# A change to a kernel

A Trainium2 kernel in raw Bass. Each change is traced through the code before it is run; then its result is given, and at the end why.

## The inputs

From the reference program:

~~~python
D_MODEL = 1024
BATCH = 1
SEQ = 128
DEPTH = 2
DEC_BATCH = 1
DEC_SEQ = 512
PAST_LEN = 256
GRID_W = 64
Q_BLOCK = 128
ROPE_THETA = 10000.0
EPS = 1e-6
N_MOD = 6
HEAD_DIM = 64
MIX_W = D_MODEL
MLA_HEADS = 6
MLA_NOPE = 32
MLA_ROPE = 32
MLA_V = 64
KV_RANK = 128
GQA_HEADS = 6
GQA_KV_HEADS = 2
GQA_GROUP = GQA_HEADS // GQA_KV_HEADS
DIFF_HEADS = 4
DIFF_QK = 32
DIFF_V = 64
MLA_W = MLA_HEADS * MLA_V
GQA_W = GQA_HEADS * HEAD_DIM
DIFF_W = DIFF_HEADS * DIFF_V
IN_SIZES = (MLA_HEADS * (MLA_NOPE + MLA_ROPE), KV_RANK, MLA_ROPE,
            GQA_HEADS * HEAD_DIM, GQA_KV_HEADS * HEAD_DIM, GQA_KV_HEADS * HEAD_DIM,
            DIFF_HEADS * 2 * DIFF_QK, DIFF_HEADS * 2 * DIFF_QK, DIFF_HEADS * DIFF_V)
IN_COLS = sum(IN_SIZES)
N_GROUPS = 4
EXPERTS_PER_GROUP = 4
N_EXPERTS = N_GROUPS * EXPERTS_PER_GROUP
TOP_K = 2
D_FF_EXPERT = 256
kernel_name = 'hybrid_diffusion_prefix_trunk_step'
~~~

The reference program's inputs, by name, type and shape:

~~~text
x_prompt: float32 [1, 128, 1024]
x_sample: float32 [1, 512, 1024]
c: float32 [1, 1024]
cache_mla_ckv: float32 [1, 2, 256, 128]
cache_mla_krope: float32 [1, 2, 256, 32]
cache_gqa_k: float32 [1, 2, 256, 2, 64]
cache_gqa_v: float32 [1, 2, 256, 2, 64]
cache_diff_k: float32 [1, 2, 256, 4, 2, 32]
cache_diff_v: float32 [1, 2, 256, 4, 64]
c_ctx: float32 [1024]
norm1_g: float32 [2, 1024]
norm2_g: float32 [2, 1024]
w_mod: float32 [2, 1024, 6144]
b_mod: float32 [2, 6144]
w_in: float32 [2, 1024, 1952]
mla_kv_norm_g: float32 [2, 128]
mla_w_uk: float32 [2, 128, 6, 32]
mla_w_uv: float32 [2, 128, 6, 64]
gqa_q_norm_g: float32 [2, 64]
gqa_k_norm_g: float32 [2, 64]
diff_lambda: float32 [2, 4, 32]
diff_norm_g: float32 [2, 64]
w_out: float32 [2, 1024, 1024]
moe_w_group: float32 [2, 1024, 4]
moe_b_group: float32 [2, 4]
moe_w_router: float32 [2, 1024, 16]
moe_b_router: float32 [2, 16]
moe_w_gate: float32 [2, 16, 1024, 256]
moe_w_up: float32 [2, 16, 1024, 256]
moe_w_down: float32 [2, 16, 256, 1024]
final_norm_g: float32 [1024]
~~~

## The kernel

This version passes the check below. Parts that the changes do not touch are left out, as marked.

~~~python
from contextlib import ExitStack, nullcontext
import numpy as np
import concourse.bass as bass
from concourse import mybir
F32 = mybir.dt.float32
I32 = mybir.dt.int32
ALU = mybir.AluOpType
ACT = mybir.ActivationFunctionType
AX = mybir.AxisListType
P = 128
D = 1024
KC = D // P
DEPTH = 2
T_CTX, T_LAT, PAST = 128, 512, 256
NT = (T_CTX + T_LAT) // P
# ... lines 16 to 19 left out
HM, HG, GKV, GJ, HD = 6, 6, 2, 3, 4
FF = 256
NE, NGRP, EPG = 16, 4, 4
BLK = [(0, 512), (512, 928), (928, 1440), (1440, 1952)]
N_PAIR = 2 * NT * P
# ... lines 25 to 31 stand in the diff
KEYS = NU * P
N_PR = 10
N_U = 8
# ... lines 35 to 49 left out
RING = 4
N_MOD = 12
MOD_FIRST = 4
# ... lines 53 to 69 left out
def trunk(nc, a, o):
    def scratch(name, shape, dt=F32):
        return nc.dram_tensor(name, shape, dt).ap()
    mod_rows = scratch("mod_rows", (DEPTH, 2, 6 * D))
# ... lines 74 to 76 left out
    with ctx:
        def sb(name, cols, dt=F32):
            return ctx.enter_context(nc.sbuf_tensor(name, [P, cols], dt))
        def sem(name):
            return ctx.enter_context(nc.semaphore(name))
        x = sb("x", NT * D)
        hT_region = sb("hT_region", KC * NT * P)
        ring = sb("ring", RING * 4096)
        arena = sb("arena", 6 * KEYS + NU * 768 + NT * D)
        qT = sb("qT", 2 * D)
        work = sb("work", 3072)
        k_tok = sb("k_tok", 2 * 640)
        ckvT = sb("ckvT", P)
        ident = sb("ident", P)
        ones = sb("ones", P)
        tri = sb("tri", P)
        rope = sb("rope", NT * 96)
# ... lines 94 to 96 left out
        df_col = sb("df_col", 1)
        sel64 = sb("sel64", 2)
# ... lines 99 to 104 stand in the diff
        wuv = sb("wuv", 384)
        cond = sb("cond", KC * 2)
        cond_e = sb("cond_e", KC * 2)
        silu_c = sb("silu_c", KC * 2)
        modrow = sb("modrow", 2 * 512)
# ... lines 110 to 112 left out
        sums = sb("sums", 2 * MAPS)
# ... lines 114 to 123 left out
        rout_w = sb("rout_w", 2 * NT)
# ... lines 125 to 129 left out
        ps = ctx.enter_context(nc.psum_tensor("ps", [P, 8, 512], F32))
        x_t = [x[:, t * D:(t + 1) * D] for t in range(NT)]
        hT = hT_region[:].rearrange("p (c n) -> p c n", c=KC)
        slot = [ring[:, s * 4096:(s + 1) * 4096] for s in range(RING)]
        kT = arena[:, 0:6 * KEYS].rearrange("p (j n) -> p j n", j=6)
        V0 = 6 * KEYS
        V = arena[:, V0:V0 + NU * 768].rearrange("p (u n) -> p u n", u=NU)
# ... lines 137 to 154 stand in the diff
        pr = [[ring[:, 3 * 4096 + 768 * (2 * s + k):3 * 4096 + 768 * (2 * s + k + 1)] for k in range(2)]
              for s in range(2)] + [[ring[:, 4 * 4096 - 1024:4 * 4096 - 256], q_tok[0][:, 0:768]]]
        prT = [work[:, 1536 * s:1536 * (s + 1)] for s in range(2)]
        dbuf = modrow[:, 0:768]
        dctx = ckvT[:]
        sq = modrow[:, 768:1024]
# ... lines 161 to 173 left out
        lam = small[:, 90:91]
        neglam = small[:, 91:92]
# ... lines 176 to 184 stand in the diff
        silu_v = silu_c[:].rearrange("p (k c) -> p k c", k=2)
        w_landed = [sem(f"w_landed{s}") for s in range(RING)]
        wgu_landed = [[sem(f"wgu_landed{l}_{s}") for s in range(RING)] for l in range(DEPTH)]
        wd_landed = [[sem(f"wd_landed{l}_{s}") for s in range(2)] for l in range(DEPTH)]
        s_setup_dma = sem("s_setup_dma")
        s_small = sem("s_small")
# ... lines 191 to 201 stand in the diff
        s_yin = [sem(f"s_yin{t}") for t in range(NT)]
        s_fill = sem("s_fill")
        s_final = sem("s_final")
        c_const = sem("c_const")
        c_cond = sem("c_cond")
        c_e = sem("c_e")
        x_ready = sem("x_ready")
        mod_done = sem("mod_done")
        mod_evac = sem("mod_evac")
        a1_ready = sem("a1_ready")
# ... lines 212 to 215 left out
        hT_evac = sem("hT_evac")
# ... lines 217 to 226 left out
        qt_done = sem("qt_done")
        qt_evac_d = sem("qt_evac_d")
        qt_evac_a = sem("qt_evac_a")
        s_done = sem("s_done")
# ... lines 231 to 235 left out
        pv_done = sem("pv_done")
# ... lines 237 to 253 left out
        h2T_evac_a = sem("h2T_evac_a")
# ... lines 255 to 276 left out
        y1_ready = sem("y1_ready")
# ... lines 278 to 280 left out
        f_out = sem("f_out")
        NP = NT * N_PR
        NS = 2 * NP
        NUT = NT * N_U
# ... lines 285 to 287 left out
        def row_b(v, n, parts=P):
            return v.unsqueeze(0).to_broadcast([parts, n])
        def key_norm_rows(pool, l, t, rsqrt):
            pool.wait_ge(ss9_ready, l * NT + t + 1)
            rsqrt(rs9, ss9, 9).then_inc(rs9_ready, 1)
            if t == 0:
# ... lines 294 to 296 left out
                for dst, src in (
# ... lines 298 to 303 left out
                    pool.dma_start(dst, src).then_inc(s_ctxout, 16)
# ... lines 305 to 340 left out
        def _(sp):
            for k, src in enumerate((a["c_ctx"], a["c"][0])):
                sp.dma_start(cond[:, k * KC:(k + 1) * KC], src.rearrange("(p c) -> p c", c=KC)).then_inc(s_cond, 16)
            def slot_free(g):
                uk, ul, ui, _ = USES[USE_BEFORE[g]]
                if uk == "mod":
                    sp.wait_ge(mod_done, ul * N_MOD + ui + 1)
                elif uk == "in":
                    sp.wait_ge(z_done, ul * 4 * NT + 4 * (NT - 1) + ui + 1)
                    if ui == 3:
                        sp.wait_ge(pv_done, (ul + 1) * NUT)
                elif uk == "out":
                    sp.wait_ge(wo_done, ul * 15 + 3 * (NT - 1) + ui + 1)
                elif USES[g][0] == "moe":
                    sp.wait_ge(gu_done[ul], ui + 1)
                else:
                    for tile in range(ui % RING, ui + 1, RING):
                        if tile >= MIN_ET - RING:
                            with if_used(sp, tile):
                                sp.wait_ge(gu_done[ul], tile + 1)
            def tile_expert(l, i):
                return sp.snap(l * NE + sp.value_load(experts_i[0:1, i:i + 1], min_val=0, max_val=NE - 1))
            def down_weights(l, i):
                with if_used(sp, i):
                    if i >= 2:
                        sp.wait_ge(dn_done[l], i - 1)
                    else:
                        sp.wait_ge(wo_done, l * 15 + 15)
# ... lines 369 to 371 left out
            for g, (kind, l, i, at) in enumerate(USES):
                if kind == "moe" and i == 0:
                    load_tiles_used(sp, l)
                if kind == "moe" and i == 1:
                    sp.wait_ge(s_hg[l][0], 16)
                to = slot[at]
                if kind == "moe":
                    with if_used(sp, i):
                        slot_free(g)
                        dst = to.rearrange("p (c k n) -> p c k n", c=KC, k=2)
                        e = tile_expert(l, i)
                        for k, name in enumerate(("moe_w_gate", "moe_w_up")):
                            sp.dma_start(dst[:, :, k, :],
# ... lines 385 to 387 left out
                        down_weights(l, i - 1)
# ... lines 389 to 394 stand in the diff
                    c0, c1 = WO_COLS[i]
                    wo, dst = a["w_out"][l], to[:, 0:KC * (c1 - c0)].rearrange("p (c n) -> p c n", c=KC)
                    for rows, p0, c_ in ((wo[0:384], 0, 0), (wo[384:576], 0, 3), (wo[576:768], 64, 3),
# ... lines 398 to 400 left out
                        sp.dma_start(dst[p0:p0 + np_, c_:c_ + nc_, :],
                                     rows.rearrange("(c p) n -> p c n", p=np_)[:, :, c0:c1]
                                     ).then_inc(w_landed[at], 16)
                    continue
                name, (c0, c1) = {"mod": ("w_mod", (i * 512, (i + 1) * 512)), "in": ("w_in", BLK[min(i, 3)])}[kind]
                sp.dma_start(to[:, 0:KC * (c1 - c0)].rearrange("p (c n) -> p c n", c=KC),
                             a[name][l].rearrange("(p c) n -> p c n", c=KC)[:, :, c0:c1]
                             ).then_inc(w_landed[at], 16)
        @block.gpsimd
        def _(pool):
            dma = pool.dma_start
# ... lines 412 to 441 left out
            pool.drain()
# ... lines 443 to 456 stand in the diff
                roots[0] += 1
                pool.wait_ge(eps_in, roots[0])
                return pool.tensor_tensor(out, v, negh[:, 0:n], ALU.pow)
            def mod_store(l, j):
# ... lines 461 to 477 stand in the diff
                    (df_col[0:64, :], a["diff_norm_g"][l].unsqueeze(1)),
# ... lines 479 to 509 stand in the diff
                    ).then_inc(s_vcache, 16)
# ... lines 511 to 526 stand in the diff
                    if t >= 1:
                        key_norm_rows(pool, l, t - 1, rsqrt)
                key_norm_rows(pool, l, NT - 1, rsqrt)
                if l == 0:
                    dma(y_rows[MIN_ET * P:, :].rearrange("(i p) n -> p i n", p=P),
                        x_t[0].unsqueeze(1).to_broadcast([P, N_ET - MIN_ET, D])).then_inc(s_fill, 16)
                def squares(t):
                    pool.wait_ge(o_evac, l * 2 * NT + 2 * t + 2)
                    if t >= 1:
                        pool.wait_ge(ms_done, l * NT + t)
                    pool.tensor_tensor(sq.rearrange("p (c n) -> p c n", c=2), oT[:, 6:8, t * P:(t + 1) * P],
                                       oT[:, 6:8, t * P:(t + 1) * P], ALU.mult).then_inc(sq_ready, 1)
                def factors(t):
                    n = 2 * (l * NT + t)
                    pool.wait_ge(ms_used, l * NT + t + 1)
                    pool.tensor_tensor(msv[:], msv[:], rec1[:], ALU.mult).then_inc(p_fac, 1)
                    pool.wait_ge(p_fac, n + 1)
                    rsqrt(msv[:], msv[:], 4).then_inc(p_fac, 1)
                    pool.wait_ge(p_fac, n + 2)
# ... lines 546 to 577 stand in the diff
                if l == 0:
                    pool.wait_ge(s_fill, 16)
                def y_store(i):
                    with if_used(pool, i):
                        pool.wait_ge(y_evac_d[l], i + 1)
                        pool.wait_ge(y_evac_a[l], i + 1)
                        dma(y_rows[i * P:(i + 1) * P, :], y_out[i % 2]).then_inc(s_yout[l][i % 2], 16)
                load_tiles_used(pool, l)
                for i in range(N_ET):
                    with if_used(pool, i):
# ... lines 588 to 593 left out
                            in_offset=bass.IndirectOffsetOnAxis(ap=idx[:, i:i + 1], axis=0)
# ... lines 595 to 604 stand in the diff
                    y_store(i)
# ... lines 606 to 608 left out
                for t in range(NT):
                    for k in range(2):
                        pool.indirect_dma_start(
                            out=y_in[t][k], out_offset=None, in_=y_rows,
                            in_offset=bass.IndirectOffsetOnAxis(ap=slots_i[:, k * NT + t:k * NT + t + 1], axis=0)
                        ).then_inc(s_yin[t], 16)
                if l + 1 < DEPTH:
                    norm1_root(l + 1, 0)
                    norm1_root(l + 1, 1)
                    value_loads(l + 1)
            def y_leaves(t):
# ... lines 620 to 626 stand in the diff
                if t >= 1:
                    y_leaves(t - 1)
            y_leaves(NT - 1)
            pool.wait_ge(s_final, 16 * (NT + 1))
            pool.wait_ge(s_ctxout, DEPTH * 96)
        @block.scalar
        def _(act):
            act.wait_ge(s_cond, 32)
# ... lines 635 to 660 stand in the diff
            for l in range(DEPTH):
                def hT_copy(t):
                    act.wait_ge(hT_done, l * 2 * NT + 2 * t + 2)
                    act.wait_ge(a1_ready, l + 1)
                    for q in range(4):
                        c = 4 + q
                        k = min(t, 1)
                        last = act.activation(hT[:, c, t * P:(t + 1) * P], ps[:, 7, q * P:(q + 1) * P],
                                              ACT.Identity, bias=mod_c[:, 0, k, c:c + 1],
                                              scale=mod_c[:, 1, k, c:c + 1])
                    last.then_inc(hT_evac, 1)
# ... lines 672 to 687 left out
                def key_copies_b(u):
                    act.wait_ge(k2_done, l * NU + u + 2)
                    act.activation(kT[:, 0:3, KCOL[u]:KCOL[u] + P],
# ... lines 691 to 700 stand in the diff
                    if t + 2 < NT:
                        norm1_sums(l, t + 2)
# ... lines 703 to 711 left out
                def query_copy(t):
                    act.wait_ge(qt_done, l * 2 * NT + 2 * t + 2)
                    act.activation(qT[:, (t % 2) * D + 512:(t % 2) * D + 1024], ps[:, 5, :], ACT.Copy
                                   ).then_inc(qt_evac_a, 1)
                def probs(k, m):
                    t, p = divmod(k, N_PR)
                    n = 2 * k + m
                    act.wait_ge(m_ready, l * NS + n + 1)
# ... lines 720 to 723 left out
                def probsT(k, b):
# ... lines 725 to 728 left out
                    if t * N_U + u >= 2:
                        act.wait_ge(pv_done, l * NUT + t * N_U + u - 1)
# ... lines 731 to 736 left out
                def out_copy(t, half):
                    act.wait_ge(pv_done, l * NUT + t * N_U + 4 * half + 4)
# ... lines 739 to 767 left out
                def h2T_copy(t):
# ... lines 769 to 771 left out
                    act.activation(h2T[:, 4:8, :], ps[:, 7, :].rearrange("p (c n) -> p c n", c=4),
                                   ACT.Copy).then_inc(h2T_evac_a, 1)
# ... lines 774 to 806 left out
                def scale_first(t):
                    act.wait_ge(s_yin[t], l * 32 + 32)
                    act.activation(y_in[t][0], y_in[t][0], ACT.Copy, scale=rout_w[:, t:t + 1]).then_inc(y1_ready, 1)
# ... lines 810 to 824 left out
        def _(dve):
            tt, ts, stt, cp = dve.tensor_tensor, dve.tensor_scalar, dve.scalar_tensor_tensor, dve.tensor_copy
            red = dve.tensor_reduce
            dve.wait_ge(c_e, 1)
            ts(cond_e[:], cond_e[:], 1.0, None, ALU.add)
            dve.drain()
            dve.reciprocal(cond_e[:], cond_e[:])
# ... lines 832 to 849 stand in the diff
                def hT_copy(t):
                    dve.wait_ge(hT_done, l * 2 * NT + 2 * t + 1)
                    for c in range(4):
                        k = min(t, 1)
                        last = ts(hT[:, c, t * P:(t + 1) * P], ps[:, 7, c * P:(c + 1) * P],
                                  mod_c[:, 1, k, c:c + 1], mod_c[:, 0, k, c:c + 1], ALU.mult, ALU.add)
                    last.then_inc(hT_evac, 1)
                def rotate(t, src, H, w, outs):
                    tab = rope[:, t * 96:(t + 1) * 96]
# ... lines 859 to 871 left out
                def z_block(t, b):
# ... lines 873 to 876 left out
                    if b == 0:
                        dve.wait_ge(k2_done, l * NU + t + 2)
                        if t == 2:
                            dve.wait_ge(s_ctxout, l * 96 + 96)
# ... lines 881 to 907 left out
                    elif b == 2:
# ... lines 909 to 921 left out
                        rotate(t, z[:, 256:512].rearrange("p (h n) -> p h n", h=8), 8, 16,
                               [q_tok[t][:, 768:1024].rearrange("p (h n) -> p h n", h=8)]).then_inc(z_used_d, 1)
                    else:
# ... lines 925 to 928 left out
                        q3 = q_tok[t][:, 384:768].rearrange("p (h n) -> p h n", h=HG)
                        tt(q3, q3, rs9[:, 1:7].unsqueeze(2).to_broadcast([P, HG, 64]), ALU.mult)
                        k3 = kt[:, 256:384].rearrange("p (g n) -> p g n", g=GKV)
                        tt(k3, k3, rs9[:, 7:9].unsqueeze(2).to_broadcast([P, GKV, 64]),
                           ALU.mult)
# ... lines 934 to 949 stand in the diff
                dve.drain()
                red(lam4[:, 0:2], lw, AX.X, ALU.add).then_inc(lam_s, 1)
# ... lines 952 to 955 left out
                ts(neglam, lam, lconst[:, 0:1], -1.0, ALU.add, ALU.mult)
                dve.drain()
                def query_copy(t):
                    dve.wait_ge(qt_done, l * 2 * NT + 2 * t + 1)
                    cp(qT[:, (t % 2) * D:(t % 2) * D + 512], ps[:, 4, :]).then_inc(qt_evac_d, 1)
                def row_max(k, m):
                    t, p = divmod(k, N_PR)
                    dve.wait_ge(s_done, l * NS + 2 * k + m + 1)
# ... lines 964 to 970 left out
                def probsT(k):
# ... lines 972 to 974 left out
                    dve.wait_ge(pv_done, l * NUT + t * N_U + u - 1)
                    cp(prT[u % 2][:, 512:1024], ps[:, 5, :]).then_inc(pt_evac[1], 1)
                def difference(k):
# ... lines 978 to 980 left out
                    dve.wait_ge(exp_done, l * NS + 2 * k + 2)
                    dve.reciprocal(coef[:, 0:1], sums[:, c + 1:c + 2])
                    dve.drain()
                    stt(coef[:, 1:2], sums[:, c:c + 1], neglam, coef[:, 0:1], ALU.mult, ALU.mult)
# ... lines 985 to 987 left out
                    if p in (6, 8):
                        to = dbuf if t else dctx
                        if p == 8:
                            dve.wait_ge(pt_done[min(t, 1)], units_before(l, t, 6, min(t, 1)) + 1)
# ... lines 992 to 998 stand in the diff
                    s_ = sums[:, MAPS * (t % 2):MAPS * (t % 2 + 1)]
# ... lines 1000 to 1035 left out
                def x_add(t, b):
                    c0, c1 = WO_COLS[b]
                    n = 3 * t + b
                    if n == 0:
                        dve.wait_ge(s_gate1, (l + 1) * 32)
                        dve.wait_ge(s_fill, 16)
                    dve.wait_ge(wo_done, l * 15 + n + 1)
                    tt(xo_tmp[:, 0:c1 - c0], ps[:, n % 4, 0:c1 - c0], (gate1l if t else gate1c)[:, c0:c1], ALU.mult)
                    dve.drain()
                    tt(x_t[t][:, c0:c1], x_t[t][:, c0:c1], xo_tmp[:, 0:c1 - c0], ALU.add).then_inc(xo_done, 1)
                    dve.drain()
# ... lines 1047 to 1053 stand in the diff
                    dve.wait_ge(rs2_ready, l * NT + t + 1)
                    stt(h2, x_t[t], rs2[:, t:t + 1], a2b[:, k, :], ALU.mult, ALU.mult)
                    dve.drain()
                    tt(h2, h2, b2b[:, k, :], ALU.add).then_inc(h2_ready, 1)
# ... lines 1058 to 1062 left out
                def logits_in(t):
                    dve.wait_ge(rt_done, l * NT + t + 1)
                    tt(logits[:, t, :], ps[:, 6, 0:20], b_rt[:], ALU.add).then_inc(lg_ready, 1)
# ... lines 1066 to 1116 left out
                tt(r_M, r_O1, r_O2, ALU.add).then_inc(r_mask, 1)
# ... lines 1118 to 1223 left out
                for i in range(N_ET + 1):
# ... lines 1225 to 1227 left out
                        hidden(i)
                    if i + 1 < N_ET:
# ... lines 1230 to 1245 stand in the diff
                final_scale(t)
        @block.tensor
        def _(pe):
            mm = pe.matmul
            def tr(out, in_):
                return pe.transpose(out, in_, ident[:])
            pe.sem_inc(k2_done, 1)
            pe.sem_inc(hT_evac, 1)
# ... lines 1254 to 1259 stand in the diff
                if l * N_MOD + j >= 2:
                    pe.wait_ge(mod_evac, l * N_MOD + j - 1)
                w = slot[USES[g][3]].rearrange("p (c n) -> p c n", c=KC)
                for c in range(KC):
                    for h in range(2):
# ... lines 1265 to 1273 stand in the diff
                    g = USE_AT[kind, l, i]
                    pe.wait_ge(w_landed[USES[g][3]], USE_CUM[g])
                    return slot[USES[g][3]]
# ... lines 1277 to 1282 stand in the diff
                def z_block(t, b):
                    if t == 0:
                        w_slots["in", b] = landed("in", b)
                        if b == 0:
                            pe.wait_ge(mod_evac, l * N_MOD + MOD_FIRST)
                        pe.wait_ge(hT_evac, l * 2 * NT + 3)
                    else:
# ... lines 1290 to 1292 left out
                        pe.wait_ge(hT_evac, l * 2 * NT + 2 * t + 3)
# ... lines 1294 to 1297 left out
                                  start=(c == 0), stop=(c == KC - 1))
                    last.then_inc(z_done, 1)
# ... lines 1300 to 1306 stand in the diff
                    tr(ps[:, 4, 0:128], kt[:, 0:128])
                    tr(ps[:, 4, 128:256], kt[:, 256:384])
                    tr(ps[:, 4, 256:384], kt[:, 384:512])
                    tr(ps[:, 4, 384:512], kt[:, 512:640]).then_inc(k1_done, 1)
                def keys2(u):
# ... lines 1312 to 1314 left out
                    for j in range(3):
                        mm(ps[:, 5, j * P:(j + 1) * P], wuk[:, j * P:(j + 1) * P], ckvT[:], start=True, stop=False)
                        mm(ps[:, 5, j * P:(j + 1) * P], kt[:, 128:256], ident[:], start=False, stop=True)
                    mm(ps[:, 6, 0:384], ckvT[:], wuv[:], start=True, stop=True).then_inc(k2_done, 1)
# ... lines 1319 to 1338 left out
                def queries_T(t):
                    pe.wait_ge(k_ready, l * NT + t + 1)
                    pe.wait_ge(z_used_a, l * 3 * NT + 3 * t + 3)
                    for r in range(2):
# ... lines 1343 to 1345 left out
                        last.then_inc(qt_done, 1)
                def scores(k):
                    t, p = divmod(k, N_PR)
                    block_, plane, rows, n, _ = pair_of(p)
# ... lines 1350 to 1352 left out
                    if k >= 1:
                        pe.wait_ge(m_ready, l * NS + 2 * k)
                    if k == N_PR:
                        pe.wait_ge(mod_evac, (l + 1) * N_MOD)
                    q = qT[:, (t % 2) * D + block_ * P:(t % 2) * D + (block_ + 1) * P]
                    if t == 0:
                        for m, r in enumerate(rows):
                            mm(ps[:, 2 * m, 0:P], q[r:r + n, :], kT[r:r + n, plane, 768:896],
                               start=True, stop=True).then_inc(s_done, 1)
                        return
                    for c in range(2):
                        for m, r in enumerate(rows):
                            last = mm(ps[:, 2 * m + c, 0:384], q[r:r + n, :],
                                      kT[r:r + n, plane, 384 * c:384 * (c + 1)], start=True, stop=True)
                            if c == 1:
                                last.then_inc(s_done, 1)
                def probsT(k):
                    t, p = divmod(k, N_PR)
                    u = UNIT_OF[p]
                    if p < 6:
                        pe.wait_ge(exp_done, l * NS + 2 * k + 2)
# ... lines 1374 to 1398 left out
                def values(k):
# ... lines 1400 to 1416 left out
                    last.then_inc(pv_done, 1)
                def square_sums(t):
                    pe.wait_ge(sq_ready, l * NT + t + 1)
                    pe.wait_ge(pt_evac[2], units_before(l, t + 1, 6, 2) if t + 1 < NT else (l + 1) * (NUT - N_U))
# ... lines 1421 to 1438 left out
                pe.wait_ge(hT_evac, (l + 1) * (2 * NT) + 1)
# ... lines 1440 to 1462 left out
                def out_block(t, b):
# ... lines 1464 to 1468 left out
                    else:
                        pe.wait_ge(m_ready, (l + 1) * NS)
# ... lines 1471 to 1477 left out
                def h2T_rounds(t):
# ... lines 1479 to 1482 left out
                    else:
                        pe.wait_ge(lg_ready, l * NT + t)
                        pe.wait_ge(h2T_evac_a, l * NT + t)
# ... lines 1486 to 1489 left out
                def router(t):
                    pe.wait_ge(h2T_evac_d, l * NT + t + 1)
                    pe.wait_ge(h2T_evac_a, l * NT + t + 1)
# ... lines 1493 to 1536 left out
                def gate_up(i):
                    with if_used(pe, i):
# ... lines 1539 to 1544 left out
                        elif l + 1 < DEPTH:
                            pe.wait_ge(mod_evac, (l + 1) * N_MOD + MOD_FIRST)
# ... lines 1547 to 1558 left out
                def down(i):
                    with if_used(pe, i):
# ... lines 1561 to 1565 left out
                        w = w_dn[i % 2].rearrange("p (c n) -> p c n", c=2)
# ... lines 1567 to 1570 left out
                        last.then_inc(dn_done[l], 1)
# ... lines 1572 to 1577 stand in the diff
                    if i >= 1:
# ... lines 1579 to 1585 left out
_INS = ['x_prompt', 'x_sample', 'c', 'cache_mla_ckv', 'cache_mla_krope', 'cache_gqa_k', 'cache_gqa_v',
# ... lines 1587 to 1599 left out
    row, col = (n // GRID_W).astype(np.float32), (n % GRID_W).astype(np.float32)
# ... lines 1601 to 1629 left out
~~~

## The check

Each version is built for the chip and then run in the instruction-level simulator with its race detector on. The run must end, and the outputs must be finite and agree with the reference within bounds. A version can fail by a data race, a semaphore race, a deadlock, NaN or inf, wrong values, a read of memory that it has not written, or a refusal by the build. The simulator fills memory that was never written with NaN and refuses most reads of bytes that still belong to an earlier tile. The race detector takes semaphore waits and drains, with what follows from them, as order. Queue order serves between TensorE's matmuls and transposes, except in the row-tile case below; on another engine it does not order a compute instruction's write after an earlier compute instruction's read, whatever the distance. It also counts as data races, when nothing orders them, two engines on one PSUM bank and 32-partition quadrant, reads included; two matmuls from different row tiles of one tiling mode into one bank and quadrant; and two Pool instructions in which different Q7 cores both read or both write the same 16 partitions, the cores being counted from each operand's start partition. A wait on an engine's compute instruction covers its earlier compute instructions. Most reads of SBUF or PSUM bytes last written under another tensor's name are refused, padding included.

## Change 1, to the kernel above

~~~diff
--- before.py
+++ after.py
@@ -25,7 +25,8 @@
 N_ET = (N_PAIR + NE * (P - 1)) // P
 N_SLOT = N_ET * P
 MIN_ET = -(-N_PAIR // P)
-N_SMALL_IN = 19
+N_SMALL_IN = 20
+N_SMALL_FIRST = 12
 NU = 2 + NT
 KCOL = [0, 128, 768, 256, 384, 512, 640]
 SEEN = [0, 1, 3, 4, 5, 6]
@@ -99,6 +100,7 @@
         lam_in = sb("lam_in", 128)
         lconst = sb("lconst", 8)
         n1col = sb("n1col", KC)
+        b1col = sb("b1col", 2 * KC)
         w_rt = sb("w_rt", KC * 20)
         b_rt = sb("b_rt", 20)
         wuk = sb("wuk", 3 * P)
@@ -137,18 +139,19 @@
         Q0 = V0 + NU * 768
         q_tok = [arena[:, Q0 + t * D:Q0 + (t + 1) * D] for t in range(NT)]
         gate1c, gate1l = arena[:, 1024:2048], arena[:, 0:1024]
-        a2b = arena[:, 2048:4096].rearrange("p (k n) -> p k n", k=2)
-        b2b = arena[:, 4096:6144].rearrange("p (k n) -> p k n", k=2)
-        gate2b = arena[:, 6144:8192].rearrange("p (k n) -> p k n", k=2)
-        gain_b = arena[:, 8192:9216]
+        b2b = arena[:, 2048:4096].rearrange("p (k n) -> p k n", k=2)
+        gate2c = arena[:, 4096:5120]
+        gain_f = arena[:, 0:1024]
+        gain_b = q_tok[1]
+        a2b = arena[:, Q0 + 2 * D:Q0 + 4 * D].rearrange("p (k n) -> p k n", k=2)
         w_dn = [arena[:, 9216 + 2048 * s:9216 + 2048 * (s + 1)] for s in range(2)]
         y_out = [arena[:, 13312 + 1024 * s:13312 + 1024 * (s + 1)] for s in range(2)]
         hg = [hT_region[:, 1024 * s:1024 * (s + 1)] for s in range(2)]
         hgT = [hT_region[:, 2048 + 1024 * s:2048 + 1024 * (s + 1)].rearrange("p (c n) -> p c n", c=KC)
                for s in range(2)]
         y_in = [[v[:, 1024 * k:1024 * (k + 1)] for k in range(2)]
-                for v in (hT_region[:, 0:2048], hT_region[:, 2048:4096], w_dn[0], w_dn[1],
-                          arena[:, 13312:15360])]
+                for v in (hT_region[:, 0:2048], hT_region[:, 2048:4096], arena[:, V0 + 4 * 768:V0 + 4 * 768 + 2048],
+                          arena[:, Q0 + D:Q0 + 3 * D], arena[:, Q0 + 3 * D:Q0 + 5 * D])]
         xn = [work[:, 1024 * s:1024 * (s + 1)] for s in range(2)]
         rope_c = work[:, 2048:2560]
         rope_s = work[:, 2560:3072]
@@ -176,9 +179,15 @@
         ss2, rs2 = small[:, 104:109], small[:, 109:114]
         ssf, rsf = small[:, 114:119], small[:, 119:124]
         k_view = [k_tok[:, 640 * s:640 * (s + 1)] for s in range(2)]
+        gate2l = modrow[:, 0:D]
         def mod_rows_of(j):
-            r, c = 64 * (j // 4 % 2), 256 * (j % 4)
+            if j < MOD_FIRST:
+                r = 32 * (j // 2)
+                return [modrow[r:r + 2, 512 * (j % 2) + 256 * h:512 * (j % 2) + 256 * (h + 1)] for h in range(2)]
+            r, c = (64, 0)[j // 4 - 1], 256 * (j % 4)
             return [modrow[r + 32 * h:r + 32 * h + 2, c:c + 256] for h in range(2)]
+        def mod_colsT(l):
+            return ps[:, 6, 384:416] if l == 0 else ps[:, 7, 0:32]
         def mod_bank(j):
             return 2 + j % 2 if j < MOD_FIRST else 1 + 2 * (j % 2)
         mod_c = modcol[:].rearrange("p (j k c) -> p j k c", j=2, k=2)
@@ -191,11 +200,15 @@
         s_vcache = sem("s_vcache")
         s_cond = sem("s_cond")
         s_modbias = sem("s_modbias")
-        s_rowout = [sem(f"s_rowout{s}") for s in range(3)]
-        s_modcol = sem("s_modcol")
+        s_rowout = [sem(f"s_rowout{s}") for s in range(2)]
+        s_x0 = sem("s_x0")
+        s_rope = sem("s_rope")
+        s_first = sem("s_first")
+        modT_done = sem("modT_done")
         s_ctxout = sem("s_ctxout")
         s_gate1 = sem("s_gate1")
         s_bcast = sem("s_bcast")
+        s_gate2 = sem("s_gate2")
         s_hout = sem("s_hout")
         s_hg = [[sem(f"s_hg{l}_{s}") for s in range(2)] for l in range(DEPTH)]
         s_yout = [[sem(f"s_yout{l}_{s}") for s in range(2)] for l in range(DEPTH)]
@@ -389,6 +402,10 @@
                     if i == N_ET - 1:
                         down_weights(l, i)
                     continue
+                if kind == "in" and i == 0 and l == 0:
+                    sp.wait_ge(w_landed[2], 16)
+                if kind == "in" and i == 1 and l >= 1:
+                    sp.wait_ge(s_yin[1], l * 32)
                 if USE_BEFORE[g] is not None:
                     slot_free(g)
                 if kind == "out":
@@ -443,14 +460,7 @@
             pool.memset(sel64[64:128, 1:2], 1.0 / 64)
             pool.drain()
             pool.sem_inc(c_const, 1)
-            dma(x_t[0], a["x_prompt"][0]).then_inc(s_setup_dma, 16)
-            dma(x[:, D:].rearrange("p (t n) -> p t n", t=NT - 1),
-                a["x_sample"][0].rearrange("(t p) n -> p t n", p=P)).then_inc(s_setup_dma, 16)
-            for l in range(DEPTH):
-                for k in range(2):
-                    dma(mod_rows[l, k], a["b_mod"][l]).then_inc(s_modbias, 16)
-            dma(rope[:].rearrange("p (t n) -> p t n", t=NT),
-                a["rope_table"].rearrange("(t p) n -> p t n", p=P)).then_inc(s_setup_dma, 16)
+            dma(x_t[0], a["x_prompt"][0]).then_inc(s_x0, 16)
             roots = [0]
             def rsqrt(out, v, n):
                 pool.tensor_scalar(v, v, EPS, None, ALU.add).then_inc(eps_in, 1)
@@ -461,17 +471,20 @@
                 pool.wait_ge(mod_evac, l * N_MOD + j + 1)
                 for h, rows_ in enumerate(mod_rows_of(j)):
                     dma(mod_rows[l, :, j * 512 + 256 * h:j * 512 + 256 * (h + 1)], rows_, accum_op=ALU.add
-                        ).then_inc(s_rowout[j // 4], 16)
-            def mod_columns(l):
-                pool.wait_ge(s_rowout[0], 128 * (l + 1))
-                if l >= 1:
-                    pool.wait_ge(hT_evac, l * 2 * NT + 1)
-                for k in range(2):
-                    dma(mod_c[:, :, k, :],
-                        mod_rows[l, k, 0:2 * D].rearrange("(j p c) -> p j c", j=2, c=KC)
-                        ).then_inc(s_modcol, 16)
+                        ).then_inc(s_rowout[j // 4 - 1], 16)
             def small_in(l):
+                k2 = k_tok[:].rearrange("p (b n) -> p b n", b=2)
                 return [
+                    (n1col[:], a["norm1_g"].rearrange("l (p c) -> l p c", c=KC)[l]),
+                    (b1col[:].rearrange("p (j c) -> p j c", j=2),
+                     a["b_mod"][l, 0:2 * D].rearrange("(j p c) -> p j c", j=2, c=KC)),
+                    (k2[:, :, 0:128], a["cache_mla_ckv"][0, l].rearrange("(b p) n -> p b n", p=P)),
+                    (k2[:, :, 160:192], a["cache_mla_krope"][0, l].rearrange("(b p) n -> p b n", p=P)),
+                    (k2[:, :, 224:256], a["cache_mla_krope"][0, l].rearrange("(b p) n -> p b n", p=P)),
+                    (k2[:, :, 256:384], a["cache_gqa_k"][0, l].rearrange("(b p) g n -> p b (g n)", p=P)),
+                    (k2[:, :, 384:640], a["cache_diff_k"][0, l].rearrange("(b p) h k n -> p b (h k n)", p=P)),
+                    (wuk[:].rearrange("p (h n) -> p h n", h=HM)[:, :, 0:32], a["mla_w_uk"][l]),
+                    (wuv[:], a["mla_w_uv"].rearrange("l r h e -> l r (h e)")[l]),
                     (kv_g[:], row_b(a["mla_kv_norm_g"][l], RANK)),
                     (qn_g[:], row_b(a["gqa_q_norm_g"][l], 64)),
                     (kn_g[:], row_b(a["gqa_k_norm_g"][l], 64)),
@@ -479,31 +492,17 @@
                     (df_col[64:128, :], a["diff_norm_g"][l].unsqueeze(1)),
                     (lam_in[:], row_b(a["diff_lambda"].rearrange("l a b -> l (a b)")[l], 128)),
                     (lconst[:], row_b(a["layer_consts"][l], 8)),
-                    (n1col[:], a["norm1_g"].rearrange("l (p c) -> l p c", c=KC)[l]),
                     (w_rt[:].rearrange("p (c n) -> p c n", c=KC)[:, :, 0:4],
                      a["moe_w_group"].rearrange("l (p c) n -> l p c n", c=KC)[l]),
                     (w_rt[:].rearrange("p (c n) -> p c n", c=KC)[:, :, 4:20],
                      a["moe_w_router"].rearrange("l (p c) n -> l p c n", c=KC)[l]),
                     (b_rt[:, 0:4], row_b(a["moe_b_group"][l], 4)),
                     (b_rt[:, 4:20], row_b(a["moe_b_router"][l], 16)),
-                    (wuk[:].rearrange("p (h n) -> p h n", h=HM)[:, :, 0:32], a["mla_w_uk"][l]),
-                    (wuv[:], a["mla_w_uv"].rearrange("l r h e -> l r (h e)")[l]),
-                    (k_tok[:].rearrange("p (b n) -> p b n", b=2)[:, :, 0:128],
-                     a["cache_mla_ckv"][0, l].rearrange("(b p) n -> p b n", p=P)),
-                    (k_tok[:].rearrange("p (b n) -> p b n", b=2)[:, :, 160:192],
-                     a["cache_mla_krope"][0, l].rearrange("(b p) n -> p b n", p=P)),
-                    (k_tok[:].rearrange("p (b n) -> p b n", b=2)[:, :, 224:256],
-                     a["cache_mla_krope"][0, l].rearrange("(b p) n -> p b n", p=P)),
-                    (k_tok[:].rearrange("p (b n) -> p b n", b=2)[:, :, 256:384],
-                     a["cache_gqa_k"][0, l].rearrange("(b p) g n -> p b (g n)", p=P)),
-                    (k_tok[:].rearrange("p (b n) -> p b n", b=2)[:, :, 384:640],
-                     a["cache_diff_k"][0, l].rearrange("(b p) h k n -> p b (h k n)", p=P)),
                 ]
             def small_loads(l, k0, k1):
-                for dst, src in small_in(l)[k0:k1]:
-                    dma(dst, src).then_inc(s_small, 16)
+                for k, (dst, src) in enumerate(small_in(l)[k0:k1]):
+                    dma(dst, src).then_inc(s_first if k0 + k < N_SMALL_FIRST else s_small, 16)
             def value_loads(l):
-                pool.wait_ge(x_ready, l * NT + NT)
                 dma(V[:, 0:2, 384:512], a["cache_gqa_v"][0, l].rearrange("(b p) g n -> p b (g n)", p=P)
                     ).then_inc(s_vcache, 16)
                 dma(V[:, 0:2, 512:768], a["cache_diff_v"][0, l].rearrange("(b p) h n -> p b (h n)", p=P)
@@ -511,16 +510,22 @@
             def norm1_root(l, t):
                 pool.wait_ge(ss1_ready, l * NT + t + 1)
                 rsqrt(rs1[:, t:t + 1], ss1[:, t:t + 1], 1).then_inc(rs1_ready, 1)
-            small_loads(0, 0, N_SMALL_IN)
+            small_loads(0, 0, N_SMALL_FIRST)
+            dma(rope[:].rearrange("p (t n) -> p t n", t=NT),
+                a["rope_table"].rearrange("(t p) n -> p t n", p=P)).then_inc(s_rope, 16)
+            norm1_root(0, 0)
+            pool.wait_ge(w_landed[0], 32)
+            dma(x[:, D:].rearrange("p (t n) -> p t n", t=NT - 1),
+                a["x_sample"][0].rearrange("(t p) n -> p t n", p=P)).then_inc(s_setup_dma, 16)
+            small_loads(0, N_SMALL_FIRST, N_SMALL_IN)
             value_loads(0)
-            pool.wait_ge(s_modbias, 64)
+            for l in range(DEPTH):
+                for k in range(2):
+                    dma(mod_rows[l, k], a["b_mod"][l]).then_inc(s_modbias, 16)
             for l in range(DEPTH):
                 if l == 0:
-                    for j in range(MOD_FIRST):
-                        mod_store(0, j)
-                        if j < 2:
-                            norm1_root(0, j)
-                    mod_columns(0)
+                    norm1_root(0, 1)
+                    pool.wait_ge(s_modbias, 64)
                 for t in range(NT):
                     if t >= 2:
                         norm1_root(l, t)
@@ -546,32 +551,33 @@
                     pool.tensor_tensor(fac[:, 12:16], msv[:], rec1[:], ALU.mult).then_inc(fac_ready, 1)
                 for j in range(MOD_FIRST, N_MOD):
                     mod_store(l, j)
-                for k in range(3):
+                for k in range(2):
                     pool.wait_ge(s_rowout[k], 128 * (l + 1))
-                for t in range(NT - 1):
-                    squares(t)
-                    factors(t)
-                squares(NT - 1)
-                pool.wait_ge(pv_done, (l + 1) * NUT)
-                pool.wait_ge(s_ctxout, l * 96 + 96)
-                dma(gate1c, row_b(mod_rows[l, 0, 2 * D:3 * D], D)).then_inc(s_gate1, 16)
-                dma(gate1l, row_b(mod_rows[l, 1, 2 * D:3 * D], D)).then_inc(s_gate1, 16)
                 def rows(dst, j):
                     for k in range(2):
                         dma(dst[:, k, :], row_b(mod_rows[l, k, j * D:(j + 1) * D], D)
                             ).then_inc(s_bcast, 16)
-                rows(a2b, 4)
+                for t in range(NT - 1):
+                    squares(t)
+                    factors(t)
+                    if t == 2:
+                        pool.wait_ge(qt_done, l * 2 * NT + 8)
+                        dma(gain_b, row_b(a["norm2_g"][l], D)).then_inc(s_bcast, 16)
+                        rows(a2b, 4)
+                pool.wait_ge(s_done, (l + 1) * NS)
+                pool.wait_ge(s_ctxout, l * 96 + 96)
+                dma(gate1c, row_b(mod_rows[l, 0, 2 * D:3 * D], D)).then_inc(s_gate1, 16)
+                dma(gate1l, row_b(mod_rows[l, 1, 2 * D:3 * D], D)).then_inc(s_gate1, 16)
                 rows(b2b, 3)
-                rows(gate2b, 5)
-                dma(gain_b, row_b(a["norm2_g"][l], D)).then_inc(s_bcast, 16)
+                squares(NT - 1)
                 factors(NT - 1)
+                pool.wait_ge(pv_done, (l + 1) * NUT)
+                dma(gate2c, row_b(mod_rows[l, 0, 5 * D:6 * D], D)).then_inc(s_gate2, 16)
                 for t in range(NT):
                     pool.wait_ge(ss2_ready, l * NT + t + 1)
                     rsqrt(rs2[:, t:t + 1], ss2[:, t:t + 1], 1).then_inc(rs2_ready, 1)
                     pool.wait_ge(h2_ready, l * NT + t + 1)
                     dma(h_rows[t * P:(t + 1) * P, :], h2).then_inc(s_hout, 16)
-                if l + 1 < DEPTH:
-                    mod_store(l + 1, 0)
                 pool.wait_ge(slots_ready, l + 1)
                 pool.wait_ge(idx_ready, l + 1)
                 pool.wait_ge(s_hout, l * 80 + 80)
@@ -595,10 +601,12 @@
                         ).then_inc(s_hg[l][i % 2], 16)
                     if i >= 3:
                         y_store(i - 3)
-                    if i == 1 and l + 1 < DEPTH:
-                        for j in range(1, MOD_FIRST):
-                            mod_store(l + 1, j)
-                        mod_columns(l + 1)
+                    if i == 1:
+                        if l + 1 < DEPTH:
+                            pool.wait_ge(modT_done, l + 2)
+                        dma(gate2l, row_b(mod_rows[l, 1, 5 * D:6 * D], D)).then_inc(s_gate2, 16)
+                        if l + 1 == DEPTH:
+                            dma(gain_f, row_b(a["final_norm_g"], D)).then_inc(s_final, 16)
                     if 3 <= i < 9 and l + 1 < DEPTH:
                         small_loads(l + 1, N_SMALL_IN * (i - 3) // 6, N_SMALL_IN * (i - 2) // 6)
                 for i in range(N_ET - 3, N_ET):
@@ -620,7 +628,6 @@
                 pool.wait_ge(f_out, t + 1)
                 dst = o["y_prompt"][0] if t == 0 else o["y_sample"][0, (t - 1) * P:t * P, :]
                 dma(dst, x_t[t]).then_inc(s_final, 16)
-            dma(gain_b, row_b(a["final_norm_g"], D)).then_inc(s_final, 16)
             for t in range(NT):
                 pool.wait_ge(f_ss, t + 1)
                 rsqrt(rsf[:, t:t + 1], ssf[:, t:t + 1], 1).then_inc(f_rs, 1)
@@ -635,26 +642,27 @@
             act.activation(cond_e[:], cond[:], ACT.Exp, scale=-1.0).then_inc(c_e, 1)
             def mod_copy(l, j):
                 act.wait_ge(mod_done, l * N_MOD + j + 1)
-                if j >= 8:
-                    act.wait_ge(s_rowout[0], 128 * (l + 1))
-                elif l >= 1:
-                    act.wait_ge(s_rowout[j // 4], 128 * l)
-                    act.wait_ge(s_rowout[2], 128 * l)
+                if l >= 1 and j < 8:
+                    act.wait_ge(s_rowout[1 if j < MOD_FIRST else 0], 128 * l)
                 for h, rows_ in enumerate(mod_rows_of(j)):
                     last = act.activation(rows_, ps[64 * h:64 * h + 2, mod_bank(j), 0:256], ACT.Copy)
                 last.then_inc(mod_evac, 1)
             def norm1_sums(l, t):
-                act.wait_ge(x_ready, l * NT + t + 1)
+                if l >= 1:
+                    act.wait_ge(x_ready, (l - 1) * NT + t + 1)
+                elif t == 0:
+                    act.wait_ge(s_x0, 16)
+                else:
+                    act.wait_ge(s_setup_dma, 16)
                 if t >= 2:
                     act.wait_ge(hT_done, l * 2 * NT + 2 * (t - 1))
                 act.activation(xn[t % 2], x_t[t], ACT.Square, scale=D ** -0.5,
                                accum_out=ss1[:, t:t + 1]).then_inc(ss1_ready, 1)
+            norm1_sums(0, 0)
             for j in range(MOD_FIRST):
                 mod_copy(0, j)
-                if j < 2:
-                    norm1_sums(0, j)
             def final_sums(t):
-                act.wait_ge(x_ready, DEPTH * NT + t + 1)
+                act.wait_ge(x_ready, (DEPTH - 1) * NT + t + 1)
                 act.activation(work[:, 1024 * (t % 2):1024 * (t % 2 + 1)], x_t[t], ACT.Square, scale=D ** -0.5,
                                accum_out=ssf[:, t:t + 1]).then_inc(f_ss, 1)
                 act.drain()
@@ -691,10 +699,13 @@
                                    ps[:, 5, 0:384].rearrange("p (j n) -> p j n", j=3), ACT.Copy)
                     act.activation(V[:, u, 0:384], ps[:, 6, 0:384], ACT.Copy).then_inc(kB_evac, 1)
                 hT_copy(0)
-                act.wait_ge(x_ready, l * NT + NT)
+                if l >= 1:
+                    act.wait_ge(x_ready, (l - 1) * NT + 1)
                 for u in range(2):
                     key_copies_a(u)
                     key_copies_b(u)
+                if l == 0:
+                    norm1_sums(0, 1)
                 for t in range(NT):
                     if t >= 1:
                         key_copies_a(1 + t)
@@ -832,18 +843,33 @@
             dve.drain()
             tt(silu_c[:], cond[:], cond_e[:], ALU.mult).then_inc(c_cond, 1)
             dve.wait_ge(c_const, 1)
-            dve.wait_ge(s_setup_dma, 48)
-            dve.sem_inc(x_ready, NT)
             def final_scale(t):
                 dve.wait_ge(s_final, 16)
                 dve.wait_ge(f_rs, t + 1)
-                stt(x_t[t], x_t[t], rsf[:, t:t + 1], gain_b, ALU.mult, ALU.mult).then_inc(f_out, 1)
+                stt(x_t[t], x_t[t], rsf[:, t:t + 1], gain_f, ALU.mult, ALU.mult).then_inc(f_out, 1)
+            def add_experts(l, t):
+                dve.wait_ge(s_yin[t], l * 32 + 32)
+                dve.wait_ge(y1_ready, l * NT + t + 1)
+                if t < 2:
+                    dve.wait_ge(s_gate2, l * 32 + 32)
+                y1, y2 = y_in[t]
+                stt(y1, y2, rout_w[:, NT + t:NT + t + 1], y1, ALU.mult, ALU.add)
+                dve.drain()
+                tt(y1, y1, gate2l if t else gate2c, ALU.mult)
+                dve.drain()
+                tt(x_t[t], x_t[t], y1, ALU.add).then_inc(x_ready, 1)
+                dve.drain()
             for l in range(DEPTH):
-                dve.wait_ge(s_modcol, l * 32 + 32)
-                dve.wait_ge(s_small, (l + 1) * (16 * N_SMALL_IN))
-                for k in range(2):
-                    last = stt(mod_c[:, 1, k, :], mod_c[:, 1, k, :], 1.0, n1col[:], ALU.add, ALU.mult)
-                last.then_inc(a1_ready, 1)
+                def mod_columns():
+                    dve.wait_ge(modT_done, l + 1)
+                    dve.wait_ge(s_first, (l + 1) * (16 * N_SMALL_FIRST))
+                    tt(mod_c, mod_colsT(l).rearrange("p (j c k) -> p j k c", j=2, k=2),
+                       b1col[:].rearrange("p (j c) -> p j c", j=2).unsqueeze(2).to_broadcast([P, 2, 2, KC]), ALU.add)
+                    dve.drain()
+                    for k in range(2):
+                        last = stt(mod_c[:, 1, k, :], mod_c[:, 1, k, :], 1.0, n1col[:], ALU.add, ALU.mult)
+                    last.then_inc(a1_ready, 1)
+                    dve.drain()
                 def norm_x(t):
                     dve.wait_ge(rs1_ready, l * NT + t + 1)
                     ts(xn[t % 2], x_t[t], rs1[:, t:t + 1], None, ALU.mult).then_inc(xn_ready, 1)
@@ -934,16 +960,24 @@
                         dve.drain()
                         dve.sem_inc(k_ready, 1)
                 norm_x(0)
+                mod_columns()
                 hT_copy(0)
+                if l >= 1:
+                    add_experts(l - 1, 2)
+                else:
+                    dve.wait_ge(s_rope, 16)
                 for t in range(NT):
                     if t + 1 < NT:
                         norm_x(t + 1)
                     z_block(t, 0)
                     z_block(t, 1)
+                    if l >= 1 and t < 2:
+                        add_experts(l - 1, 3 + t)
                     z_block(t, 2)
                     if t + 1 < NT:
                         hT_copy(t + 1)
                     z_block(t, 3)
+                dve.wait_ge(s_small, (l + 1) * (16 * (N_SMALL_IN - N_SMALL_FIRST)))
                 lp = lam_in[:].rearrange("p (a k n) -> p a k n", a=2, k=2)
                 lw = rope_c[:, 0:64].rearrange("p (a n) -> p a n", a=2)
                 tt(lw, lp[:, :, 0, :], lp[:, :, 1, :], ALU.mult)
@@ -992,7 +1026,7 @@
                         elif t >= 2:
                             dve.wait_ge(pt_done[1], units_before(l, t - 1, 7, 1) + 1)
                         elif t == 1:
-                            for j in range(3):
+                            for j in range(2):
                                 dve.wait_ge(s_rowout[j], 128 * (l + 1))
                     stt(to, p2, coef[:, 1:2], p1, ALU.mult, ALU.add).then_inc(d_ready, 1)
                 def mean_squares(t):
@@ -1047,7 +1081,7 @@
                 def mixer_in(t):
                     k = min(t, 1)
                     if t == 0:
-                        dve.wait_ge(s_bcast, (l + 1) * (16 * 7))
+                        dve.wait_ge(s_bcast, (l + 1) * (16 * 5))
                         for q in range(2):
                             stt(a2b[:, q, :], a2b[:, q, :], 1.0, gain_b, ALU.add, ALU.mult)
                         dve.drain()
@@ -1230,16 +1264,8 @@
                         rows_in(i + 1)
                     if i >= 1:
                         y_copy(i - 1)
-                for t in range(NT):
-                    dve.wait_ge(s_yin[t], l * 32 + 32)
-                    dve.wait_ge(y1_ready, l * NT + t + 1)
-                    y1, y2 = y_in[t]
-                    stt(y1, y2, rout_w[:, NT + t:NT + t + 1], y1, ALU.mult, ALU.add)
-                    dve.drain()
-                    tt(y1, y1, gate2b[:, min(t, 1), :], ALU.mult)
-                    dve.drain()
-                    tt(x_t[t], x_t[t], y1, ALU.add).then_inc(x_ready, 1)
-                    dve.drain()
+                for t in range(2 if l + 1 < DEPTH else NT):
+                    add_experts(l, t)
                     if l == DEPTH - 1 and t >= 2:
                         final_scale(t - 2)
             for t in (NT - 2, NT - 1):
@@ -1254,6 +1280,7 @@
             pe.sem_inc(kA_evac, 1)
             pe.sem_inc(kB_evac, 1)
             pe.wait_ge(c_cond, 1)
+            pe.wait_ge(c_const, 1)
             def mod_chunk(l, j):
                 g = USE_AT["mod", l, j]
                 pe.wait_ge(w_landed[USES[g][3]], USE_CUM[g])
@@ -1265,9 +1292,19 @@
                         last = mm(ps[64 * h:64 * h + 2, mod_bank(j), 0:256], silu_v[:, :, c],
                                   w[:, c, 256 * h:256 * (h + 1)], start=(c == 0), stop=(c == KC - 1))
                 last.then_inc(mod_done, 1)
+            def mod_T(l):
+                pe.wait_ge(mod_evac, l * N_MOD + MOD_FIRST)
+                if l >= 1:
+                    pe.wait_ge(h2T_evac_a, l * NT)
+                for j in range(2):
+                    for c in range(KC):
+                        at = 2 * (KC * j + c)
+                        last = pe.transpose(mod_colsT(l)[:, at:at + 2], modrow[32 * j:32 * j + 2, c:D:KC],
+                                            ident[32 * j:32 * j + 2, 32 * j:32 * j + 2])
+                last.then_inc(modT_done, 1)
             for j in range(MOD_FIRST):
                 mod_chunk(0, j)
-            pe.wait_ge(c_const, 1)
+            mod_T(0)
             for l in range(DEPTH):
                 w_slots = {}
                 def landed(kind, i):
@@ -1277,6 +1314,8 @@
                 def hT_round(t, r):
                     pe.wait_ge(xn_ready, l * NT + t + 1)
                     pe.wait_ge(hT_evac, l * 2 * NT + 2 * t + r + 1)
+                    if t == 0 and r == 0 and l >= 1:
+                        pe.wait_ge(a1_ready, l + 1)
                     for q in range(4):
                         last = tr(ps[:, 7, q * P:(q + 1) * P], xn[t % 2][:, 4 * r + q:D:KC])
                     last.then_inc(hT_done, 1)
@@ -1300,7 +1339,7 @@
                 def keys1(u):
                     kt = k_view[u % 2]
                     if u < 2:
-                        pe.wait_ge(s_small, (l + 1) * (16 * N_SMALL_IN))
+                        pe.wait_ge(s_first, (l + 1) * (16 * N_SMALL_FIRST))
                     else:
                         pe.wait_ge(k_ready, l * NT + u - 1)
                     pe.wait_ge(kA_evac, l * NU + u + 1)
@@ -1572,6 +1611,7 @@
                 if l + 1 < DEPTH:
                     for j in range(3, MOD_FIRST):
                         mod_chunk(l + 1, j)
+                    mod_T(l + 1)
                 load_tiles_used(pe, l)
                 rows_T(0)
                 for i in range(N_ET + 1):
~~~

### Trace

1. Hunks in order.
- Constants: `N_SMALL_IN` 20, new `N_SMALL_FIRST` 12. New SBUF `b1col`, 16 columns.
- Arena: `b2b`, `gate2c`, `gain_f`, `gain_b` and `a2b` move; `y_in[2..4]` move over V and q_tok.
- `gate2l = modrow[:, 0:D]`; `mod_rows_of` for j < 4 uses rows 0-1 and 32-33; `mod_colsT` is PSUM bank 6 or bank 7.
- Semaphores: `s_rowout` shrinks to 2, `s_modcol` goes; `s_x0`, `s_rope`, `s_first`, `modT_done`, `s_gate2` arrive.
- SP: two extra waits before "in" loads.
- Pool: loads reordered, first four mod stores and `mod_columns` removed, broadcasts moved, gate2l and gain_f loaded at i == 1.
- ACT: waits of `mod_copy` and `norm1_sums` changed.
- DVE: `mod_columns` reads PSUM; `add_experts` is split over two layers.
- PE: `mod_T` does 16 small transposes; waits on `a1_ready` and `s_first`.

2. Small-load counts. The first group is n1col, b1col, five k_tok loads, wuk, wuv, kv_g, qn_g, kn_g, which makes 12. The rest is two df_col, lam_in, lconst, two w_rt, two b_rt, which makes 8. Layer 0 gives s_first 192 and s_small 128. For layer 1 the slices at i = 3..8 are 0-3, 3-6, 6-10, 10-13, 13-16, 16-20, so the totals are 384 and 256. The waits ask for (l+1)*192 and (l+1)*128. The counts close.

3. Start-up. Can the new waits form a cycle? Pool issues x_t[0], the 12 small loads and rope, then waits for ss1 through `norm1_root(0, 0)`. ACT runs `norm1_sums(0, 0)` after `s_x0` 16, so that root proceeds. Pool then waits `w_landed[0]` 32, the second load of slot 0, which SP issues after mod chunk 0 frees it. The PE chunk needs c_cond and c_const, both earlier. The USES table is left out, so that slot 0 takes "in" 0 is not printed. ACT's `norm1_sums(0, 1)` waits `s_setup_dma` 16, issued by Pool after that wait. No cycle is visible.

4. Chunk rows. j = 0, 1 fill rows 0-1, columns 0-1023; j = 2, 3 fill rows 32-33. These are shift and scale for both conditions. In `mod_T`, `modrow[32*j:32*j+2, c:D:KC]` selects elements p*8+c, 128 of them, and `at = 2*(8*j + c)` runs 0 to 30. `mod_colsT(l)` has 32 columns. DVE reads it as `(j c k)`, which matches. b1col has the same (j p c) layout. The values close.

5. How do the 16 transposes sit on the PE array? For j = 0, input and identity both start at partition 0 with two rows. For j = 1 both start at partition 32, `ident[32:34, 32:34]`. The Trainium skill's TensorE page says that the row tile follows the operands' start partition, in 32-row strips. So c = 0..7 of j = 0 run in row tile 0, and c = 0..7 of j = 1 run in row tile 32, with the same two contraction rows and the same output shape, hence one tiling mode.

6. Where do they write? In layer 0 all 16 write `ps[:, 6, 384:416]`, partitions 0-127 of bank 6: j = 0 columns 384-399, j = 1 columns 400-415. The columns are disjoint, but bank and quadrants are the same. Is there an order between the last j = 0 transpose and the first j = 1 one? The only wait in `mod_T(0)` is `pe.wait_ge(mod_evac, 4)` before the loop. The only increment is `last.then_inc(modT_done, 1)` after it. Between lie plain `pe.transpose` calls on one queue.

7. Does queue order close it? The check takes queue order between TensorE instructions except across row tiles of one tiling mode, and it names two matmuls from different row tiles of one tiling mode into one bank and quadrant, when nothing orders them, as a data race. The skill's PSUM page agrees: software has to keep two row tiles from one bank at the same time, and overlapping writes there raised the collision error or silently wrong sums. A transpose is a matmul with transpose mode on, per the TensorE page. Nothing closes the suspicion. The unchanged `scores` gives its two maps different banks, `2 * m + c`, and waits `m_ready` before the next pair.

8. Layer 1: `mod_T(1)` waits `h2T_evac_a` NT and then repeats the pattern in bank 7. The same fault arises again. Whether the MoE rounds also write bank 7 before DVE reads it lies in lines left out.

9. DVE read of bank 6 in layer 0 against `keys2`, which writes bank 6: ACT's `key_copies_a` comes after `hT_copy(0)`, which waits `a1_ready`. The waits of keys2 are left out, so this stays unsettled. In layer 1, `hT_round` waits `a1_ready` l+1 before rewriting bank 7, which closes that pair.

10. Moved y_in. V0 = 5376 and Q0 = 10752. `y_in[2]` is 8448-10495, `y_in[3]` 11776-13823 (q_tok 1, 2), `y_in[4]` 13824-15871 (q_tok 3, 4). `add_experts(0, 2)` runs before any z block; `add_experts(0, 3)` and `(0, 4)` run within t = 0 and t = 1. The x tiles are ready in time: `norm_x(3)` is issued at t = 2 and `norm_x(4)` at t = 3. Units 4 and up of V come later. No conflict shows.

11. gate2l shares modrow with the transposed rows. Pool waits `modT_done` l+2 before loading it, so the transposes of layer l+1 have read. For l = 0 that is 2, after mod_T(0) and mod_T(1). This closes.

12. Weighing. The counts, layouts and moved buffers hold as far as printed. The fault met first is in `mod_T(0)`, ahead of the layer loop: the j = 0 and j = 1 transposes come from row tiles 0 and 32 into bank 6 on all quadrants with no semaphore between them. It stands on every schedule. The expected failure is a data race reported there; the doubt left is whether the detector treats these tiny transposes as 32-row tiles.

Verdict before the run: it fails with a data race (chance of passing: 17 in 100).

### Result

The version failed with a data race.

~~~text
PsumBankConflict: PSUM bank conflict (core 0): PE WRITE(ps) and the earlier PE WRITE(ps) both use PSUM bank 6, partitions 0-31, and nothing orders them: the earlier instruction is PE instruction #72 and engine PE is only synchronized with PE instructions through #64. PSUM collision: two Tensor Engine matmuls from different row tiles (stationary operands at SBUF partitions 0 and 32, tiling mode 32x128) write the same PSUM bank quadrant (partitions 0-127 and 0-127) without ordering. The PE array runs different row tiles of one tiling mode concurrently; on trn2 this is NRT error 1004 (PSUM_COLLISION) at 4 or more fp32 columns per matmul and silently wrong sums at 1-2 columns.
Prior Instruction I-9413 :  PE Matmult out=[dt.float32@ps_set+3470:[[4096, 128], [1, 2]]] in=[dt.float32@ident_set:[[128, 2], [1, 2]], dt.float32@modrow_set+7:[[1024, 2], [8, 128]]] start_tensor_calc=True stop_tensor_calc=True is_transpose=True tile_size=(32, 128) tile_position=(0, 0) 
Current Instruction I-9414 :  PE Matmult out=[dt.float32@ps_set+3472:[[4096, 128], [1, 2]]] in=[dt.float32@ident_set+4128:[[128, 2], [1, 2]], dt.float32@modrow_set+32768:[[1024, 2], [8, 128]]] start_tensor_calc=True stop_tensor_calc=True is_transpose=True tile_size=(32, 128) tile_position=(32, 0) 
~~~

## Trying a fix

Steps 5 to 7 found it: #72, `I-9413`, is the j = 0, c = 7 transpose at bank 6 column 398; `I-9414` is j = 1, c = 0 at column 400. The repair makes PE wait for the first row tile before starting the second, in both layers.

~~~diff
--- before.py
+++ after.py
@@ -604,5 +604,5 @@
                     if i == 1:
                         if l + 1 < DEPTH:
-                            pool.wait_ge(modT_done, l + 2)
+                            pool.wait_ge(modT_done, 2 * l + 4)
                         dma(gate2l, row_b(mod_rows[l, 1, 5 * D:6 * D], D)).then_inc(s_gate2, 16)
                         if l + 1 == DEPTH:
@@ -862,5 +862,5 @@
             for l in range(DEPTH):
                 def mod_columns():
-                    dve.wait_ge(modT_done, l + 1)
+                    dve.wait_ge(modT_done, 2 * l + 2)
                     dve.wait_ge(s_first, (l + 1) * (16 * N_SMALL_FIRST))
                     tt(mod_c, mod_colsT(l).rearrange("p (j c k) -> p j k c", j=2, k=2),
@@ -1298,9 +1298,11 @@
                     pe.wait_ge(h2T_evac_a, l * NT)
                 for j in range(2):
+                    if j == 1:
+                        pe.wait_ge(modT_done, 2 * l + 1)
                     for c in range(KC):
                         at = 2 * (KC * j + c)
                         last = pe.transpose(mod_colsT(l)[:, at:at + 2], modrow[32 * j:32 * j + 2, c:D:KC],
                                             ident[32 * j:32 * j + 2, 32 * j:32 * j + 2])
-                last.then_inc(modT_done, 1)
+                    last.then_inc(modT_done, 1)
             for j in range(MOD_FIRST):
                 mod_chunk(0, j)
~~~

Each j now increments `modT_done` on its last transpose, and j = 1 waits for 1 in layer 0 and 3 in layer 1, which orders the row tiles. DVE asks for 2 and 4, Pool for 4, so the counts close without a cycle. The first fault may have hidden another: the left-out MoE rounds could use bank 7, and reused `modrow` or arena bytes could race. That keeps the chance moderate. Chance of passing: 62 in 100.

The patched version passed the check.

The run confirms that the three hunks together close the fault in the simulator; the patched version was not run on a chip. It is a cure: the second row tile starts only after the first has completed. It gives up the overlap of the two halves of `mod_T`. No single hunk was run alone. The forecast's risk of bank 7 in left-out MoE rounds rested on unprinted lines, and no such fault showed.

## Why change 1 failed

The rule that decides the case is in the message and on the Trainium skill's PSUM page: row tiles of one tiling mode run concurrently, so software must keep them apart in one bank and quadrant. Before the change these lines had no transposes: `mod_columns` fetched the values from `mod_rows` by DMA after `s_rowout[0]`.

A chip would likely be harmed too: the message puts silently wrong sums at 1-2 columns, and each transpose here writes 2. The page measured matmuls; these transposes on a chip are not run.

The trace in hindsight. Steps 5 to 7 decided it. The message settles the doubt left in step 12, since it gives `tile_size=(32, 128)` for these transposes. Step 3 (the slot of "in" 0) and step 9 (the waits of `keys2`) rested on left-out lines and said so; the patched version, which leaves those lines as they were, shows neither as a fault in the simulator. The layer 1 repeat in bank 7, from step 8, was not reached by the failing run; the wait for `2 * l + 1` covers it as well.

To carry over. When a change adds small TensorE matmuls or transposes of one tiling mode whose operands start at different 32-partition offsets, check whether they write one PSUM bank and quadrant, and look for a semaphore wait or an explicit drain between the row tiles, since queue order does not separate them.
